# Pacing of the background work lanes between matmul pieces: when the extra half-step of the second lane runs

A Trainium2 kernel in Tile, reviewed for correctness before it was run.

## The reference

~~~python
import jax, jax.numpy as jnp
from jax import lax
import numpy as np
D_MODEL = 4096
BATCH = 1
SEQ = 256
DEPTH = 1
CHUNK = 64
GMLP_BLOCK = 128
GMLP_WIDTH = D_MODEL // 2
GMLP_GROUP_DIM = 128
GMLP_GROUPS = GMLP_WIDTH // GMLP_GROUP_DIM
DN_WIDTH = D_MODEL // 2
DN_HEAD_DIM = 128
DN_HEADS = DN_WIDTH // DN_HEAD_DIM
CONV_WIDTH = 4
NORM_EPS = 1e-6
IN_SIZES = (GMLP_WIDTH, GMLP_WIDTH, GMLP_WIDTH, 3 * DN_WIDTH, DN_WIDTH, DN_HEADS, DN_HEADS, D_MODEL, D_MODEL)
N_IN_COLS = 3 * GMLP_WIDTH + 4 * DN_WIDTH + 2 * DN_HEADS + 2 * D_MODEL
kernel_name = "hybrid_gmlp_gated_deltanet_trunk"
def rms_norm(x, g):
    xf = x.astype(jnp.float32)
    y = xf * lax.rsqrt(jnp.mean(xf * xf, axis=-1, keepdims=True) + NORM_EPS)
    return (y * g.astype(jnp.float32)).astype(x.dtype)
def layer_norm(x, g, b):
    xf = x.astype(jnp.float32)
    mu = jnp.mean(xf, axis=-1, keepdims=True)
    xc = xf - mu
    y = xc * lax.rsqrt(jnp.mean(xc * xc, axis=-1, keepdims=True) + NORM_EPS)
    return (y * g.astype(jnp.float32) + b.astype(jnp.float32)).astype(x.dtype)
def l2_normalize(x):
    return x * lax.rsqrt(jnp.sum(x * x, axis=-1, keepdims=True) + NORM_EPS)
def split_columns(proj):
    parts, start = [], 0
    for size in IN_SIZES:
        parts.append(proj[..., start:start + size])
        start += size
    return parts
def causal_depthwise_conv(x, w):
    c = x.shape[-1]
    return lax.conv_general_dilated(
        x, w[:, None, :], window_strides=(1,), padding=[(CONV_WIDTH - 1, 0)],
        dimension_numbers=("NWC", "WIO", "NWC"), feature_group_count=c)
def gmlp_spatial_gating(u, v, ln_g, ln_b, w_s, b_s):
    bsz, seq, _ = u.shape
    nb = seq // GMLP_BLOCK
    v = layer_norm(v, ln_g, ln_b)
    chunk_id = jnp.arange(GMLP_BLOCK) // CHUNK
    mask = chunk_id[None, :] <= chunk_id[:, None]
    ws = jnp.where(mask[None], w_s, jnp.zeros((), w_s.dtype))
    vb = v.reshape(bsz, nb, GMLP_BLOCK, GMLP_GROUPS, GMLP_GROUP_DIM)
    mixed = jnp.einsum("gpq,bnqgc->bnpgc", ws, vb) + b_s.T[None, None, :, :, None]
    return u * mixed.reshape(bsz, seq, GMLP_WIDTH)
def to_chunks(t):
    bsz, seq = t.shape[0], t.shape[1]
    t = t.reshape(bsz, seq // CHUNK, CHUNK, *t.shape[2:])
    return jnp.moveaxis(t, 2, 3)
def gated_delta_rule(q, k, v, beta, g):
    bsz, seq, nh, dk = q.shape
    dv = v.shape[-1]
    qc, kc, vc = to_chunks(q), to_chunks(k), to_chunks(v)
    bc, gcum = to_chunks(beta), jnp.cumsum(to_chunks(g), axis=-1)
    idx = jnp.arange(CHUNK)
    incl = idx[:, None] >= idx[None, :]
    strict = idx[:, None] > idx[None, :]
    decay = jnp.exp(jnp.where(incl, gcum[..., :, None] - gcum[..., None, :], -jnp.inf))
    kk = jnp.einsum("bnhid,bnhjd->bnhij", kc, kc)
    lmat = jnp.where(strict, bc[..., :, None] * kk * decay, 0.0)
    gam = jnp.exp(gcum)
    rhs = jnp.concatenate([bc[..., None] * vc, (bc * gam)[..., None] * kc], axis=-1)
    sol = lax.linalg.triangular_solve(jnp.eye(CHUNK, dtype=jnp.float32) + lmat, rhs,
                                      left_side=True, lower=True, unit_diagonal=True)
    u_new, k_cum = sol[..., :dv], sol[..., dv:]
    aqk = jnp.einsum("bnhid,bnhjd->bnhij", qc, kc) * decay
    q_dec = qc * gam[..., None]
    k_dec = kc * jnp.exp(gcum[..., -1:] - gcum)[..., None]
    g_end = gam[..., -1]
    def step(state, inp):
        u_i, kcum_i, aqk_i, qd_i, kd_i, ge_i = inp
        w = u_i - jnp.einsum("bhcd,bhde->bhce", kcum_i, state)
        o = jnp.einsum("bhcd,bhde->bhce", qd_i, state) + jnp.einsum("bhij,bhje->bhie", aqk_i, w)
        state = ge_i[..., None, None] * state + jnp.einsum("bhcd,bhce->bhde", kd_i, w)
        return state, o
    xs = tuple(jnp.moveaxis(t, 1, 0) for t in (u_new, k_cum, aqk, q_dec, k_dec, g_end))
    state0 = jnp.zeros((bsz, nh, dk, dv), jnp.float32)
    _, o = lax.scan(step, state0, xs)
    o = jnp.swapaxes(jnp.moveaxis(o, 0, 1), 2, 3)
    return o.reshape(bsz, seq, nh, dv)
def setup_inputs(seed: int = 0) -> dict:
    key = jax.random.key(seed)
    ks = jax.random.split(key, 20)
    f32 = jnp.float32
    nrm = lambda k, shape, scale: jax.random.normal(k, shape, f32) * scale
    x = nrm(ks[0], (BATCH, SEQ, D_MODEL), 1.0)
    norm_g = 1.0 + nrm(ks[1], (DEPTH, D_MODEL), 0.02)
    w_in = nrm(ks[2], (DEPTH, D_MODEL, N_IN_COLS), D_MODEL ** -0.5)
    conv_w = nrm(ks[3], (DEPTH, CONV_WIDTH, 3 * DN_WIDTH), CONV_WIDTH ** -0.5)
    a_log = jnp.log(jax.random.uniform(ks[4], (DEPTH, DN_HEADS), f32, 1.0, 16.0))
    dt = jnp.exp(jax.random.uniform(ks[5], (DEPTH, DN_HEADS), f32, np.log(1e-3), np.log(1e-1)))
    dt_bias = dt + jnp.log(-jnp.expm1(-dt))
    dn_norm_g = 1.0 + nrm(ks[6], (DEPTH, DN_HEAD_DIM), 0.02)
    ln_g = 1.0 + nrm(ks[7], (DEPTH, GMLP_WIDTH), 0.02)
    ln_b = nrm(ks[8], (DEPTH, GMLP_WIDTH), 0.02)
    w_s = nrm(ks[9], (DEPTH, GMLP_GROUPS, GMLP_BLOCK, GMLP_BLOCK), GMLP_BLOCK ** -0.5)
    b_s = 1.0 + nrm(ks[10], (DEPTH, GMLP_GROUPS, GMLP_BLOCK), 0.1)
    w_br_gmlp = nrm(ks[11], (DEPTH, GMLP_WIDTH, D_MODEL), GMLP_WIDTH ** -0.5)
    w_br_dn = nrm(ks[12], (DEPTH, DN_WIDTH, D_MODEL), DN_WIDTH ** -0.5)
    w_out = nrm(ks[13], (DEPTH, D_MODEL, D_MODEL), D_MODEL ** -0.5)
    final_g = 1.0 + nrm(ks[14], (D_MODEL,), 0.02)
    return {"x": x, "norm_g": norm_g, "w_in": w_in, "conv_w": conv_w, "a_log": a_log,
            "dt_bias": dt_bias, "dn_norm_g": dn_norm_g, "ln_g": ln_g, "ln_b": ln_b,
            "w_s": w_s, "b_s": b_s, "w_br_gmlp": w_br_gmlp, "w_br_dn": w_br_dn,
            "w_out": w_out, "final_g": final_g}
def reference(x, norm_g, w_in, conv_w, a_log, dt_bias, dn_norm_g, ln_g, ln_b, w_s, b_s,
              w_br_gmlp, w_br_dn, w_out, final_g):
    bsz, seq, _ = x.shape
    for l in range(DEPTH):
        h = rms_norm(x, norm_g[l])
        proj = h @ w_in[l]
        u_pre, v_pre, z_gm, qkv_pre, z_dn, b_pre, a_pre, gate_gm, gate_dn = split_columns(proj)
        y_gm = gmlp_spatial_gating(jax.nn.gelu(u_pre, approximate=False),
                                   jax.nn.gelu(v_pre, approximate=False),
                                   ln_g[l], ln_b[l], w_s[l], b_s[l])
        y_gm = (y_gm * jax.nn.silu(z_gm)) @ w_br_gmlp[l]
        qkv = jax.nn.silu(causal_depthwise_conv(qkv_pre, conv_w[l]))
        hs = (bsz, seq, DN_HEADS, DN_HEAD_DIM)
        q = l2_normalize(qkv[..., :DN_WIDTH].reshape(hs).astype(jnp.float32)) * (DN_HEAD_DIM ** -0.5)
        k = l2_normalize(qkv[..., DN_WIDTH:2 * DN_WIDTH].reshape(hs).astype(jnp.float32))
        v = qkv[..., 2 * DN_WIDTH:].reshape(hs).astype(jnp.float32)
        beta = jax.nn.sigmoid(b_pre.astype(jnp.float32))
        g = -jnp.exp(a_log[l].astype(jnp.float32)) * jax.nn.softplus(
            a_pre.astype(jnp.float32) + dt_bias[l].astype(jnp.float32))
        o = gated_delta_rule(q, k, v, beta, g)
        o = rms_norm(o, dn_norm_g[l]).astype(x.dtype).reshape(bsz, seq, DN_WIDTH)
        y_dn = (o * jax.nn.silu(z_dn)) @ w_br_dn[l]
        merged = jax.nn.sigmoid(gate_gm) * y_gm + jax.nn.sigmoid(gate_dn) * y_dn
        x = x + merged @ w_out[l]
    return rms_norm(x, final_g)
_first_inputs = setup_inputs
def setup_inputs(seed=0):
    import zlib
    import numpy as np
    out = dict(_first_inputs(seed))
    spreads = {}
    factors = {'norm_g': 4.131,
     'dn_norm_g': 8.0,
     'ln_g': 8.0,
     'ln_b': 8.0,
     'b_s': 2.962,
     'final_g': 2.784}
    for name, (base, spread) in spreads.items():
        noise = np.random.default_rng([zlib.crc32(name.encode()), seed]).standard_normal(out[name].shape)
        drawn = base * np.exp(spread * noise) if base else spread * noise
        out[name] = __import__('jax').numpy.asarray(drawn.astype(out[name].dtype))
    for name, factor in factors.items():
        out[name] = (out[name] * factor).astype(out[name].dtype)
    return out
_narrow_inputs = setup_inputs
def setup_inputs(seed=0):
    out = dict(_narrow_inputs(seed))
    wider = {'dn_norm_g': 8.32, 'ln_g': 3.78, 'ln_b': 3.86, 'final_g': 3.13}
    for name, times in wider.items():
        mean = out[name].mean()
        out[name] = (mean + times * (out[name] - mean)).astype(out[name].dtype)
    return out
_drawn_inputs = setup_inputs
def setup_inputs(seed=0):
    import zlib
    import numpy as np
    out = dict(_drawn_inputs(seed))
    spreads = {}
    factors = {}
    for name, (base, spread) in spreads.items():
        noise = np.random.default_rng([zlib.crc32(name.encode()), seed]).standard_normal(out[name].shape)
        drawn = base * np.exp(spread * noise) if base else spread * noise
        out[name] = __import__('jax').numpy.asarray(drawn.astype(out[name].dtype))
    for name, factor in factors.items():
        out[name] = (out[name] * factor).astype(out[name].dtype)
    return out
~~~

## The kernel before

This version passed the check below.

Parts that the change does not touch are left out, as marked.

~~~python
from contextlib import ExitStack
import numpy as np
import concourse.bass as bass
import concourse.tile as tile
from concourse import mybir
from concourse._compat import with_exitstack
F32 = mybir.dt.float32
F32R = mybir.dt.float32r
AF = mybir.ActivationFunctionType
ALU = mybir.AluOpType
AX = mybir.AxisListType
PSUM = bass.MemoryType.PSUM
DRAM = bass.MemoryType.DRAM
P = 128
S = 256
D = 4096
KT = D // P
W = D // 2
NC = 512
EPS = 1e-6
U0, V0, ZG0, Q0, K0, VV0, ZD0, BA0, GG0, GD0 = (
    0, 2048, 4096, 6144, 8192, 10240, 12288, 14336, 14368, 18464)
KPD = 2
LEAD = 3
BLK = 64
SUB = 32
TAIL = 5
WARM = 9
EDGE = 96
RIM = 120
XRAW = 3
SEVEN = (1, 3, 4, 6, 8, 9, 11, 13)
SEVEN_B = (4, 6, 8, 11, 13)
# ... lines 34 to 46 left out
def trunk(ctx, tc, t):
    nc = tc.nc
    V, A, T, G = nc.vector, nc.scalar, nc.tensor, nc.gpsimd
    cst = ctx.enter_context(tc.tile_pool(name="cst", bufs=1))
    wp = ctx.enter_context(tc.tile_pool(name="wp", bufs=4))
    rim = ctx.enter_context(tc.tile_pool(name="rim", bufs=1, side="right"))
    phx = ExitStack()
    xtp = phx.enter_context(tc.tile_pool(name="xtp", bufs=1))
    dr = ctx.enter_context(tc.tile_pool(name="dr", bufs=1, space=DRAM))
    pm = ctx.enter_context(tc.tile_pool(name="pm", bufs=6, space=PSUM))
    ps = ctx.enter_context(tc.tile_pool(name="ps", bufs=2, space=PSUM))
    def bank():
        return ps.tile([P, 512], F32, name="side")
    ng = cst.tile([P, KT], F32, name="ng")
    warm = cst.tile([P, 1], F32, name="warm")
    V.memset(warm, 0.0)
    A.copy(warm, warm)
    wz = wp.tile([P, KPD, NC], F32R, name="wl")[:, 0]
# ... lines 65 to 68 left out
    xs = [xtp.tile([P, 2, 4, S], F32R, name=f"xs{k}") for k in range(KT // 4)]
    ident = cst.tile([P, P], F32, name="ident")
    upr = cst.tile([P, P], F32, name="upr")
    low = cst.tile([P, P], F32, name="low")
    edge = cst.tile([P, EDGE], F32, name="edge")
    V.memset(edge, 0.0)
    V.memset(rim.tile([P, RIM], F32, name="rim"), 0.0)
    half = cst.tile([P, 8], F32, name="half")
    rstd = cst.tile([P, 2], F32, name="rstd")
    dng = cst.tile([P, P], F32, name="dng")
    alog = cst.tile([P, 16], F32, name="alog")
    dtb = cst.tile([P, 16], F32, name="dtb")
    beta = cst.tile([P, 2, 16], F32, name="beta")
    gl = cst.tile([P, 2, 16], F32, name="gl")
    glh = cst.tile([P, 2, 16], F32R, name="glh")
    gll = cst.tile([P, 2, 16], F32R, name="gll")
    gam = cst.tile([P, 16], F32, name="gam")
    kdec = cst.tile([P, 16], F32, name="kdec")
    ygs = [dr.tile([P, 4, S], F32, name=f"ygs{c}") for c in range(4)]
    yds = [dr.tile([P, 4, S], F32, name=f"yds{c}") for c in range(4)]
    pres = {(q, g): dr.tile([S + 3, NC], F32, name=f"pre{q}{g}") for q in "kqv" for g in range(4)}
    sgs = [dr.tile([P, 2, NC], F32, name=f"sgs{c}") for c in range(16)]
# ... lines 91 to 94 left out
    def rs(out, in_, n):
        G.tensor_tensor(out=out, in0=in_, in1=half[:, 0:n], op=ALU.pow)
    lanes = [[], [], []]
    wait = [0, 0, 0]
    def step(only=(0, 1, 2)):
        for i, q in enumerate(lanes):
            if i not in only:
                continue
            if wait[i] > 0:
# ... lines 104 to 112 left out
    def drain(only=None):
        while any(q for i, q in enumerate(lanes) if only is None or i in only):
            step()
    def done_by():
# ... lines 117 to 133 left out
    def fetch(job, k, apart=False):
        raw = wp.tile([P, KPD, NC], F32, name="raw", bufs=5)
# ... lines 136 to 142 left out
    def split0(raw):
        h = wp.tile([P, KPD, NC], F32R, name="wh")
        l = wp.tile([P, KPD, NC], F32R, name="wl")
# ... lines 146 to 151 left out
    def split(raw, end=False):
        pool, tag = (pd, "e") if end else (wp, "")
        h = pool.tile([P, KPD, NC], F32R, name="wh" + tag, bufs=TAIL if end else 4)
        l = pool.tile([P, KPD, NC], F32R, name="wl" + tag, bufs=TAIL if end else 4)
# ... lines 156 to 169 left out
    def block_acc(acc, names):
        apart = ("P6", "P7") if nblk[0] % 2 == 0 else ("P3", "P8")
        for n in names:
            acc[n] = bank() if n in apart else pm.tile([P, 512], F32, name="acc")
    def spare():
        return bank() if nblk[0] % 2 == 0 else pm.tile([P, 512], F32, name="acc")
# ... lines 176 to 178 left out
    def quad_mms(p, h, l, acc):
# ... lines 180 to 193 left out
        for name, (xh, xl), i in work:
            job.left[name] -= 1
            f, e = name not in job.begun, job.left[name] == 0
            job.begun.add(name)
            T.matmul(acc[name], lhsT=xh, rhs=h[:, i], start=f, stop=False)
# ... lines 199 to 218 left out
    def quad_split(p, raw):
        r0, r1 = raw
        if p.kind == "a":
            pool, n = p.job.ext
            t12 = pool.tile([P, 2, NC], F32, name="tt", bufs=n)
            t34 = pool.tile([P, 2, NC], F32, name="tt", bufs=n)
            V.tensor_tensor(out=t12[:, 0], in0=r0[:, 0], in1=r0[:, 1], op=ALU.add)
            V.tensor_tensor(out=t12[:, 1], in0=t12[:, 0], in1=r1[:, 0], op=ALU.subtract)
            h = psv.tile([P, 1, NC], F32R, name="s2", bufs=4)
            l = psv.tile([P, 1, NC], F32R, name="s2", bufs=4)
            cut(h, l, r0[:, 1:2])
            V.tensor_tensor(out=t34[:, 0], in0=r0[:, 1], in1=t12[:, 1], op=ALU.subtract)
            V.tensor_tensor(out=t34[:, 1], in0=r1[:, 1], in1=t12[:, 1], op=ALU.subtract)
            p.job.tt[p.k] = t12, t34
            return h, l
        h = wp.tile([P, KPD, NC], F32R, name="wh")
        l = wp.tile([P, KPD, NC], F32R, name="wl")
        cut(h, l, {"b": lambda: p.job.tt[p.k][0], "d": lambda: p.job.tt.pop(p.k)[1],
                   "c": lambda: r1, "n0": lambda: r0, "n1": lambda: r1}[p.kind]())
        return h, l
    def stream():
        pieces = []
        for j in jobs:
            if isinstance(j, Block):
                pieces += block_pieces(j)
            else:
                for k in range(0, j.nk, KPD):
                    pieces.append(Piece(j, k, "std", [(j, k)], k == 0, k + KPD == j.nk, [(j, k)]))
        order = []
        for p in pieces:
            order += [r for r in p.raws if r not in order[-2:]]
        raws, home, sp, acc, late = {}, {}, {}, None, []
        room = {"wp": 5, "x": XRAW}
        state = dict(got=0, made=0, pairs=0, mm=0, half=False)
        def get(upto):
            while state["got"] < min(upto, len(order)):
                n = state["got"]
                j, k = order[n]
                quad = isinstance(j, Block)
                more = quad and j.ext[0] is px
                where = "wp" if room["wp"] else "x" if room["x"] and more else None
                if where is None:
                    return
                if n > 3:
                    first_x(n)
                room[where] -= 1
                home[j, k] = where
                if not quad:
                    raws[j, k] = fetch(j, k, n == 0)
                else:
                    raw = (wp if where == "wp" else px).tile([P, KPD, NC], F32, name="raw",
                                                             bufs=5 if where == "wp" else XRAW)
                    c0, n = j.cols[0], j.cols[1] - j.cols[0]
                    nc.sync.dma_start(out=raw, in_=j.w[k * P:(k + 1) * P, c0:c0 + 2 * n].rearrange(
                        "p (c n) -> p c n", c=2)[:, :, 0:NC])
                    raws[j, k] = raw
                if n < 4:
                    first_x(n)
                state["got"] += 1
        def make():
            p = pieces[state["made"]]
            n = order.index(p.raws[-1])
            get(n + (4 if p.kind == "std" else 4 + (XRAW if p.job.ext[0] is px else 0)))
            if state["made"] == 0:
                sp[0] = split0(raws[p.raws[0]])
            elif p.kind == "std":
                split_x(state["made"])
                sp[state["made"]] = split(raws[p.raws[0]], state["made"] >= len(pieces) - TAIL)
            else:
                sp[state["made"]] = quad_split(p, [raws.get(r) for r in p.raws])
            for r in p.retire:
                raws.pop(r)
                room[home.pop(r)] += 1
            state["made"] += 1
            state["pairs"] += p.kind != "a"
        for c, p in enumerate(pieces):
            while state["made"] < len(pieces) and (
                    state["pairs"] < LEAD + 1 or pieces[state["made"]].kind == "a") and state["made"] <= c + 5:
                make()
            j = p.job
            if p.first:
                if j.before:
                    j.before()
                acc = {} if isinstance(j, Block) else [pm.tile([P, 512], F32, name="acc") for _ in range(2)]
                if isinstance(j, Block):
                    nblk[0] += 1
                    block_acc(acc, ("P8", "P4", "P2", "P3"))
            u = sp.pop(c)
            if isinstance(j, Block):
                if p.kind == "a" and "P1" not in acc:
                    block_acc(acc, ("P1", "P6", "P5", "P7"))
                quad_mms(p, *u, acc)
                j.done(acc, p)
            elif c < len(pieces) - TAIL:
                mms(j, p.k, *u, acc)
                if p.last:
                    j.done(acc)
            else:
                drain()
                mms(j, p.k, *u, acc, (0,))
                late.append((p.k, u))
            state["pairs"] -= p.kind != "a"
            state["mm"] += {"a": 3, "b": 6, "c": 6, "d": 6}.get(p.kind, 12)
            if state["mm"] >= 6 and not state["half"]:
                state["half"] = True
                if not lanes[0]:
                    step((1,))
            if state["mm"] >= 12:
                state["mm"] -= 12
                state["half"] = False
                step()
        j.done(acc, 0)
        for k, u in late:
            mms(j, k, *u, acc, (1,))
        j.done(acc, 1)
    phs, phw = ExitStack(), ExitStack()
    psv = phs.enter_context(tc.tile_pool(name="psv", bufs=1))
    px = phw.enter_context(tc.tile_pool(name="px", bufs=1))
    xraw = {}
    def first_x(i):
        if i < KT // KPD:
            xraw[i] = psv.tile([P, KPD, S], F32, name="s2", bufs=4)
            src = t["xT"][i * KPD * P:(i + 1) * KPD * P, :].rearrange("(k p) s -> p k s", p=P)
            if i == 0:
                nc.scalar.dma_start(out=ng, in_=t["norm_g"])
                nc.scalar.dma_start(out=xraw[i][:, 0], in_=src[:, 0])
                nc.sync.dma_start(out=xraw[i][:, 1], in_=src[:, 1])
            else:
                nc.sync.dma_start(out=xraw[i], in_=src)
    def split_x(i):
        if i < KT // KPD:
            r = xraw.pop(i)
            for kk in range(KPD):
                split_xk(r, kk, i * KPD + kk)
    def split_xk(r, kk, k):
        g = ng[:, k:k + 1]
        h, l = xs[k // 4][:, 0, k % 4], xs[k // 4][:, 1, k % 4]
        A.activation(h, r[:, kk], AF.Copy, scale=g)
        V.scalar_tensor_tensor(out=l, in0=r[:, kk], scalar=g, in1=h.bitcast(F32),
                               op0=ALU.mult, op1=ALU.subtract)
    st = kdec
    def norm_gen():
        yield 12
        xend = xs[KT // 4 - 1][:, 1, 3, S - 1:S].bitcast(F32)
        for m in range(2):
            for c in range(8):
                xt = px.tile([P, NC], F32, name="tt", bufs=3)
                if m == 0 and c < 3:
                    after([xt[:, 0:1]], xend)
                nc.sync.dma_start(out=xt, in_=t["x"][m * P:(m + 1) * P, c * NC:(c + 1) * NC])
                yield
                A.activation(xt, xt, AF.Square, accum_out=st[:, m * 8 + c:m * 8 + c + 1])
        yield
        ss = cst.tile([P, 2], F32, name="ss")
        V.tensor_reduce(out=ss, in_=st.rearrange("p (m c) -> p m c", m=2), axis=AX.X, op=ALU.add)
        V.tensor_scalar(out=ss, in0=ss, scalar1=1.0 / D, scalar2=EPS, op0=ALU.mult, op1=ALU.add)
        rs(rstd, ss, 2)
        yield
    def const_gen():
        yield 4
        zz = px.tile([3, NC], F32, name="zz")
        after([dng[:, 0:1], alog[:, 0:1], dtb[:, 0:1],
               ident[:, 0:1], upr[:, 0:1], low[:, 0:1], zz[:, 0:1]], rstd[:, 1:2])
        nc.sync.dma_start(out=ident, in_=t["ident"])
        nc.sync.dma_start(out=dng, in_=t["dn_norm_g"].partition_broadcast(P))
        yield 2
        nc.sync.dma_start(out=alog, in_=t["a_log"].partition_broadcast(P))
        nc.sync.dma_start(out=dtb, in_=t["dt_bias"].partition_broadcast(P))
        yield 2
        nc.sync.dma_start(out=upr, in_=t["upr"])
        nc.sync.dma_start(out=low, in_=t["low"])
        G.memset(zz, 0.0)
        yield 4
        for p in pres.values():
            nc.sync.dma_start(out=p[0:3], in_=zz)
            yield
    gforms = {q: (psv if q in SEVEN_B else px).tile([P, 2, 4, P], F32R, name=f"gf{q}") for q in SEVEN}
    bforms = {q: gforms[q] for q in SEVEN_B}
    def sums(dst, a):
        V.tensor_tensor(out=dst[:, 0], in0=a[:, 0, 1], in1=a[:, 1, 1], op=ALU.add)
        V.tensor_tensor(out=dst[:, 2], in0=a[:, 0, 0], in1=a[:, 0, 1], op=ALU.subtract)
        V.tensor_tensor(out=dst[:, 1], in0=dst[:, 0], in1=a[:, 0, 0], op=ALU.subtract)
        V.tensor_tensor(out=dst[:, 3], in0=a[:, 1, 0], in1=dst[:, 1], op=ALU.subtract)
    def forms_gen():
        yield 15
        for q in SEVEN:
            x = xs[q // 2]
            k0 = 2 * q % 4
            a = psv.tile([P, 2, 2, P], F32, name="s2", bufs=4)
            f = psv.tile([P, 4, P], F32, name="s2", bufs=4)
            V.tensor_tensor(out=a.rearrange("p k m s -> p k (m s)"), in0=x[:, 0, k0:k0 + 2].bitcast(F32),
                            in1=x[:, 1, k0:k0 + 2].bitcast(F32), op=ALU.add)
            sums(f, a)
            cut(gforms[q][:, 0], gforms[q][:, 1], f)
            yield 2
        have_forms.append(1)
    have_forms = []
    def need_forms():
        while not have_forms:
            step()
    lanes[0].append(norm_gen())
    lanes[1].append(forms_gen())
    lanes[1].append(const_gen())
    phb = ExitStack()
    pb = None
    gm = {}
    def open_b():
        nonlocal pb
        done_by()
        phw.close()
        pb = phb.enter_context(tc.tile_pool(name="pb", bufs=1, reuse_waits="tile"))
        gm["vg"] = [pb.tile([P, W], F32, name=f"vg{m}") for m in range(2)]
        wst = pb.tile([P, 16, P], F32, name="wst")
        gm["vsum"] = pb.tile([P, 8], F32, name="vsum")
        bs = pb.tile([P, 16], F32, name="bs")
        gm.update(wst=wst, bs=bs)
        def gen():
# ... lines 436 to 439 left out
            G.memset(wst[64:P, :, 0:64], 0.0)
        lanes[1].append(gen())
    def done_v(c0):
        def f(acc, p):
# ... lines 444 to 448 left out
            if next(p.job.out, "end") == "end":
                def gen():
# ... lines 451 to 455 left out
                    if c0 == 2:
                        yield from ln_gen()
                lanes[0].append(gen())
        return f
    def ln_gen():
        vg, vsum = gm["vg"], gm["vsum"]
        mu = pb.tile([P, 2], F32, name="mu")
        s2 = pb.tile([P, 8], F32, name="s2")
        V.tensor_reduce(out=mu, in_=vsum.rearrange("p (m c) -> p m c", m=2), axis=AX.X, op=ALU.add)
        V.tensor_scalar(out=mu, in0=mu, scalar1=1.0 / W, scalar2=None, op0=ALU.mult)
        for m in range(2):
            for c in range(4):
                v = vg[m][:, c * NC:(c + 1) * NC]
                V.tensor_scalar(out=v, in0=v, scalar1=mu[:, m:m + 1], scalar2=None, op0=ALU.subtract)
                j = pb.tile([P, NC], F32, name="xt", bufs=3)
                A.activation(j, v, AF.Square, accum_out=s2[:, m * 4 + c:m * 4 + c + 1])
                yield
        r = pb.tile([P, 2], F32, name="r")
        V.tensor_reduce(out=r, in_=s2.rearrange("p (m c) -> p m c", m=2), axis=AX.X, op=ALU.add)
        V.tensor_scalar(out=r, in0=r, scalar1=1.0 / W, scalar2=EPS, op0=ALU.mult, op1=ALU.add)
        r2 = pb.tile([P, 2], F32, name="r2")
        rs(r2, r, 2)
        yield 2
        for c in range(4):
            lng, lnb = (pb.tile([P, NC], F32, name="xt", bufs=3) for _ in range(2))
# ... lines 481 to 488 left out
    def done_uz(c):
        def f(acc, p):
            job = p.job
            if p.first:
                job.u = pb.tile([P, 2, NC], F32, name="gu", bufs=2)
                job.z = pb.tile([P, 2, NC], F32, name="zt", bufs=2)
                job.out = sums_out(acc, p, lambda i, m: (job.z if i else job.u)[:, m])
            if next(job.out, "end") != "end":
                return
            u, z, vg, wst, bs = job.u, job.z, gm["vg"], gm["wst"], gm["bs"]
            def gen():
                for m in range(2):
                    A.activation(u[:, m], u[:, m], AF.Gelu, scale=rstd[:, m:m + 1])
                for m in range(2):
                    A.activation(z[:, m], z[:, m], AF.Silu, scale=rstd[:, m:m + 1])
                yield
                for m in range(2):
                    V.tensor_tensor(out=z[:, m], in0=z[:, m], in1=u[:, m], op=ALU.mult)
                    b = spare()
                    for i in range(4):
                        g = c * 4 + i
                        T.matmul(b[:, i * P:(i + 1) * P], lhsT=wst[:, g], rhs=vg[m][:, g * P:(g + 1) * P],
                                 start=True, stop=True)
                    yield
                    for i in range(4):
                        g = c * 4 + i
                        o = z[:, m, i * P:(i + 1) * P]
                        V.scalar_tensor_tensor(out=o, in0=b[:, i * P:(i + 1) * P], scalar=bs[:, g:g + 1],
                                               in1=o, op0=ALU.add, op1=ALU.mult)
                    yield
                for m in range(2):
                    zm = heads(z[:, m])
                    yield from turn(zm, zm, pb.tile([P, 4, P], F32, name="yt", bufs=2))
                    nc.sync.dma_start(out=ygs[c][:, :, m * P:(m + 1) * P], in_=zm)
            lanes[0].append(gen())
        return f
    def ba_gen():
        w = pq.tile([P, KT, 32], F32, name="tok4", bufs=3)
        nc.sync.dma_start(out=w, in_=t["w_in"][:, BA0:BA0 + 32].rearrange("(k p) c -> p k c", p=P))
        yield 6
        hl = pa.tile([P, KT + 1, 2, 32], F32R, name="big")
        V.memset(hl[:, KT].bitcast(F32), 0.0)
        A.copy(hl[:, 0:KT, 0], w)
        yield
        V.tensor_tensor(out=hl[:, 0:KT, 1], in0=w, in1=hl[:, 0:KT, 0].bitcast(F32), op=ALU.subtract)
        yield 2
        b = bank()
        for k in range(KT):
            T.matmul(b, lhsT=hl[:, k:k + 2].rearrange("p k e c -> p (k e c)"), rhs=xs[k // 4][:, :, k % 4],
                     start=k == 0, stop=k == KT - 1)
            if k % 4 == 3:
                yield
        bt = pa.tile([BLK, 2, S], F32, name="tmp2", bufs=4)
        A.copy(bt, b[0:BLK].rearrange("p (e s) -> p e s", e=2))
        yield 2
        b = bank()
        for m in range(2):
            T.transpose(out=b[:, m * P:m * P + BLK], in_=bt[:, 0, m * P:(m + 1) * P], identity=ident[0:BLK, 0:BLK])
            T.transpose(out=b[:, m * P + BLK:(m + 1) * P], in_=bt[:, 1, m * P:(m + 1) * P],
                        identity=ident[0:BLK, 0:BLK])
        yield
        bv = b[:, 0:S].rearrange("p (m c) -> p m c", m=2)
        ba = pa.tile([P, 2, 32], F32, name="ba")
        A.copy(ba, bv[:, :, 32:64])
        V.tensor_tensor(out=ba, in0=ba, in1=bv[:, :, 64:96], op=ALU.add)
        V.tensor_tensor(out=ba, in0=ba, in1=bv[:, :, 0:32], op=ALU.add)
        z = pa.tile([P, 2, 16], F32, name="z")
        for m in range(2):
            A.activation(beta[:, m], ba[:, m, 0:16], AF.Sigmoid, scale=rstd[:, m:m + 1])
            V.scalar_tensor_tensor(out=z[:, m], in0=ba[:, m, 16:32], scalar=rstd[:, m:m + 1],
                                   in1=dtb, op0=ALU.mult, op1=ALU.add)
        yield
        zp = pa.tile([P, 2, 16], F32, name="zp")
        V.tensor_scalar(out=zp, in0=z, scalar1=0.0, scalar2=None, op0=ALU.max)
        u = pa.tile([P, 2, 16], F32, name="u")
        V.scalar_tensor_tensor(out=u, in0=zp, scalar=-2.0, in1=z, op0=ALU.mult, op1=ALU.add)
        A.activation(u, u, AF.Exp)
        ea = pa.tile([P, 16], F32, name="ea")
        A.activation(ea, alog, AF.Exp)
        yield
        q = pa.tile([P, 2, 16], F32, name="q")
        V.tensor_scalar(out=q, in0=u, scalar1=2.0, scalar2=None, op0=ALU.add)
        V.reciprocal(q, q)
        V.tensor_tensor(out=q, in0=q, in1=u, op=ALU.mult)
        q2 = pa.tile([P, 2, 16], F32, name="q2")
        V.tensor_tensor(out=q2, in0=q, in1=q, op=ALU.mult)
        p = pa.tile([P, 2, 16], F32, name="p")
        V.tensor_scalar(out=p, in0=q2, scalar1=1.0 / 19, scalar2=1.0 / 17, op0=ALU.mult, op1=ALU.add)
        for n in (15, 13, 11, 9, 7, 5, 3, 1):
            V.tensor_tensor(out=p, in0=p, in1=q2, op=ALU.mult)
            V.tensor_scalar(out=p, in0=p, scalar1=1.0 / n, scalar2=None, op0=ALU.add)
        V.tensor_tensor(out=p, in0=p, in1=q, op=ALU.mult)
        V.scalar_tensor_tensor(out=p, in0=p, scalar=2.0, in1=zp, op0=ALU.mult, op1=ALU.add)
        for m in range(2):
            V.scalar_tensor_tensor(out=gl[:, m], in0=p[:, m], scalar=-1.0, in1=ea, op0=ALU.mult, op1=ALU.mult)
        yield
        V.tensor_copy(glh, gl)
        V.tensor_tensor(out=gll, in0=gl, in1=glh.bitcast(F32), op=ALU.subtract)
        b = bank()
        T.matmul(b[:, 0:16], lhsT=upr, rhs=gl[:, 1], start=True, stop=True)
        T.matmul(b[:, 16:32], lhsT=low, rhs=gl[:, 0], start=True, stop=True)
        A.activation(gam, b[:, 0:16], AF.Exp)
        A.activation(kdec, b[:, 16:32], AF.Exp)
        yield
    pha, phq = ExitStack(), ExitStack()
    pa = pq = None
    def open_a():
        nonlocal pa, pq
        done_by()
        phb.close()
        phs.close()
        pa = pha.enter_context(tc.tile_pool(name="pa", bufs=1, side="right", reuse_waits="tile"))
        pq = phq.enter_context(tc.tile_pool(name="pq", bufs=1, side="right", reuse_waits="tile"))
        lowr = pa.tile([P, P], F32R, name="lowr")
        V.tensor_copy(lowr, low)
        kTs["lowr"] = lowr
        lanes[1].append(ba_gen())
    dn_done = [0]
    kTs, qTs, ktk, vtk, zgs = {}, {}, {}, {}, {}
    def tok4():
        return pq.tile([P, 2, NC], F32, name="tok4", bufs=3)
    def tmp2():
        return pa.tile([P, 4, P], F32, name="tmp2", bufs=4)
    def bc(a):
        return a.unsqueeze(2).broadcast_to([P, 4, P])
    def done_conv(kind, g):
        c0 = {"q": 0, "k": W, "v": 2 * W}[kind] + g * NC
        pre = pres[kind, g]
        def f(acc):
            def gen():
                while dn_done[0] < g - 1:
                    yield
                x = (tok4() if kind == "q" else
                     pa.tile([P, 2, NC], F32, name=kind + "tok", bufs=2))
                for m in range(2):
                    A.activation(x[:, m], acc[m], AF.Copy, scale=rstd[:, m:m + 1])
                yield
                G.dma_start(out=pre[3:].rearrange("(m p) c -> p m c", m=2), in_=x)
                yield
                for i in (3, 0, 1, 2):
                    cw = pq.tile([P, NC], F32, name="cw", bufs=2)
                    G.dma_start(out=cw, in_=t["conv_w"][i, c0:c0 + NC].partition_broadcast(P))
                    if i < 3:
                        h = tok4()
                        G.dma_start(out=h, in_=pre[i:i + S].rearrange("(m p) c -> p m c", m=2))
                    yield 2
                    for m in range(2):
                        if i == 3:
                            V.tensor_tensor(out=x[:, m], in0=x[:, m], in1=cw, op=ALU.mult)
                        else:
                            V.tensor_tensor(out=h[:, m], in0=h[:, m], in1=cw, op=ALU.mult)
                            V.tensor_tensor(out=x[:, m], in0=x[:, m], in1=h[:, m], op=ALU.add)
                yield
                A.activation(x, x, AF.Silu)
                if kind == "v":
                    vtk[g] = x
                    return
                ss = pa.tile([P, 2, 4], F32, name="ss" + kind)
                for m in range(2):
                    sq = tmp2()
                    A.activation(sq, heads(x[:, m]), AF.Square)
                    V.tensor_reduce(out=ss[:, m], in_=sq, axis=AX.X, op=ALU.add)
                yield
                sf = ss.rearrange("p m h -> p (m h)")
                V.tensor_scalar(out=sf, in0=sf, scalar1=EPS, scalar2=None, op0=ALU.add)
                r = pa.tile([P, 2, 4], F32, name="r" + kind)
                rf = r.rearrange("p m h -> p (m h)")
                rs(rf, sf, 8)
                if kind == "q":
                    G.tensor_scalar(out=rf, in0=rf, scalar1=float(P) ** -0.5, scalar2=None, op0=ALU.mult)
                yield 2
                xT = pa.tile([P, 4, S], F32, name=kind + "T", bufs=2)
                for m in range(2):
                    V.tensor_tensor(out=heads(x[:, m]), in0=heads(x[:, m]), in1=bc(r[:, m]), op=ALU.mult)
                    yield from turn(xT[:, :, m * P:(m + 1) * P], heads(x[:, m]), tmp2())
                if kind == "k":
                    ktk[g], kTs[g] = x, xT
                else:
                    qTs[g] = xT
                    lanes[1].append(dn_gen(g))
                yield
            lanes[0].append(gen())
        return f
    def done_zd(g):
        def f(acc):
            z = pa.tile([P, 2, 4, P], F32, name="zg", bufs=2)
            zgs[g] = z
            def gen():
                for m in range(2):
                    A.activation(z[:, m], acc[m].rearrange("p (h e) -> p h e", h=4), AF.Silu,
                                 scale=rstd[:, m:m + 1])
                yield
                V.tensor_tensor(out=z.rearrange("p m h e -> p (m h) e"), in0=z.rearrange("p m h e -> p (m h) e"),
                                in1=dng.unsqueeze(1).broadcast_to([P, 8, P]), op=ALU.mult)
                yield
            lanes[0].append(gen())
        return f
    def dn_gen(g):
        kT, qT, kt, vt = kTs.pop(g), qTs.pop(g), ktk.pop(g), vtk.pop(g)
        h0 = g * 4
        bp = beta[:, :, h0:h0 + 4]
        nts, ats = [], []
        nscr = dr.tile([32, SUB, SUB], F32, name="nscr", bufs=2)
        for m in range(2):
            gh = pa.tile([P, 4, P], F32R, name="tmp2", bufs=4)
            gw = pa.tile([P, 4, P], F32R, name="tmp2", bufs=4)
            for dst, src in ((gh, glh), (gw, gll)):
                V.tensor_tensor(out=dst, in0=upr.unsqueeze(1).broadcast_to([P, 4, P]),
                                in1=bc(src.bitcast(F32)[:, m, h0:h0 + 4]), op=ALU.mult)
            yield 2
            b = bank()
            T.matmul(b, lhsT=kTs["lowr"], rhs=gh.rearrange("p h e -> p (h e)"), start=True, stop=False)
            T.matmul(b, lhsT=kTs["lowr"], rhs=gw.rearrange("p h e -> p (h e)"), start=False, stop=True)
# ... lines 702 to 705 left out
            nt = pa.tile([P, 4, P], F32, name=f"nt{m}")
            at = pa.tile([P, 4, P], F32, name=f"at{m}")
# ... lines 708 to 731 left out
        nl = pa.tile([P, SUB, SUB], F32, name="big")
        xs = pa.tile([P, 8, SUB], F32, name="xs")
        tm = pa.tile([P, 8, SUB], F32, name="tm")
# ... lines 735 to 750 left out
        xscr = dr.tile([32, SUB, SUB], F32, name="xscr", bufs=2)
        big = pa.tile([P, 4, 4, P], F32, name="big")
# ... lines 753 to 864 left out
        s2 = pa.tile([P, 2, 4], F32, name="s2")
# ... lines 866 to 871 left out
        r = pa.tile([P, 2, 4], F32, name="r8")
# ... lines 873 to 887 left out
    def done_gate(i):
        def f(acc):
            z = px.tile([P, 2, NC], F32, name="sg", bufs=3)
            def gen():
# ... lines 892 to 894 left out
                nc.sync.dma_start(out=sgs[i], in_=z)
            lanes[0].append(gen())
        return f
    def sums_out(acc, p, z):
# ... lines 899 to 912 left out
    def done_gates(i0):
        def f(acc, p):
            job = p.job
            if p.first:
                job.z = [px.tile([P, 2, NC], F32, name="sg", bufs=3) for _ in range(2)]
                job.out = sums_out(acc, p, lambda c, m: job.z[c][:, m])
            if next(job.out, "end") == "end":
                def gen():
                    for c in range(2):
# ... lines 922 to 924 left out
                        nc.sync.dma_start(out=sgs[i0 + 2 * c], in_=job.z[c])
                lanes[0].append(gen())
        return f
    phc, phy = ExitStack(), ExitStack()
# ... lines 929 to 932 left out
    def open_c():
        nonlocal pc
        phx.close()
        pc = phc.enter_context(tc.tile_pool(name="pc", bufs=1, reuse_waits="tile"))
# ... lines 937 to 940 left out
        for i in range(4):
            ys[i] = pc.tile([P, 2, 4, S], F32R, name=f"ys{i}")
            halves(ys[i], stage[i])
        for i in (4, 5):
            ys[i] = pc.tile([P, 2, 4, S], F32R, name=f"ys{i}")
    def open_c2():
        drain((0,))
        phq.close()
        pc2 = phc2.enter_context(tc.tile_pool(name="pc2", bufs=1, reuse_waits="tile"))
        for i in (6, 7):
            ys[i] = pc2.tile([P, 2, 4, S], F32R, name=f"ys{i}")
        def gen():
            for i in range(4, 7):
                while dn_done[0] < i - 3:
                    yield
                yield from get_y(i)
        lanes[2].append(gen())
    def halves(y, x):
        A.copy(y[:, 0], x)
# ... lines 960 to 966 left out
    def open_y():
        while dn_done[0] < 5 or lanes[2]:
            step()
        drain((0,))
        pha.close()
        py = phy.enter_context(tc.tile_pool(name="py", bufs=1, side="right", reuse_waits="tile"))
        for d in range(8):
            xo[d] = py.tile([P, 2, 4, S], F32R, name=f"xo{d}")
        xo["pool"] = pht.enter_context(tc.tile_pool(name="pyt", bufs=1, side="right", reuse_waits="tile"))
    sig, part = {}, {}
    def sg():
        return pc.tile([P, 2, NC], F32, name="sg", bufs=4)
    def before_br(d, second):
        def f():
            if second and not xo:
                open_y()
            sig[d] = sg()
# ... lines 984 to 988 left out
    def done_br(d, second):
        def f(acc):
            s = sig.pop(d)
            if d == 1 and not second:
                open_c2()
            def gen():
                for m in range(2):
                    V.tensor_tensor(out=s[:, m], in0=acc[m], in1=s[:, m], op=ALU.mult)
                if not second:
                    yield
                    nc.sync.dma_start(out=sgs[2 * d], in_=s)
# ... lines 1000 to 1004 left out
                tt = xo["pool"].tile([P, 2, 4, P], F32, name="tt", bufs=1)
                for m in range(2):
# ... lines 1007 to 1011 left out
                    yield
            lanes[0].append(gen())
        return f
    phd = ExitStack()
    pd = None
    fin = {}
    def open_d():
# ... lines 1019 to 1023 left out
        pd = phd.enter_context(tc.tile_pool(name="pd", bufs=1, reuse_waits="tile"))
        fin["o"] = [pd.tile([P, D], F32, name=f"fo{m}") for m in range(2)]
        fin["s"] = pd.tile([P, P], F32, name="fs")[:, 0:16]
        fin["pre"] = pd.tile([P, P], F32, name="pre")[:, 0:2]
    xin = {}
    def before_out(c):
        def f():
            if c == 0:
                open_d()
            xin[c] = [pd.tile([P, NC], F32, name="xin", bufs=4) for _ in range(2)]
            for m in range(2):
                nc.sync.dma_start(out=xin[c][m], in_=t["x"][m * P:(m + 1) * P, c * NC:(c + 1) * NC])
            fin[c] = pd.tile([P, NC], F32, name="fg", bufs=2)
            nc.sync.dma_start(out=fin[c], in_=t["final_g"][c * NC:(c + 1) * NC].partition_broadcast(P))
        return f
    def done_out(c):
        cs = slice(c * NC, (c + 1) * NC)
        def one(acc, m):
            x = xin[c][m]
            V.tensor_tensor(out=x, in0=acc[m], in1=x, op=ALU.add)
            j = pd.tile([P, NC], F32, name="junk", bufs=1)
            A.activation(j, x, AF.Square, accum_out=fin["s"][:, m * 8 + c:m * 8 + c + 1])
            V.tensor_tensor(out=fin["o"][m][:, cs], in0=x, in1=fin[c], op=ALU.mult)
        def f(acc, only=None):
            if only is not None:
                one(acc, only)
                store(only)
                return
            def gen():
# ... lines 1053 to 1055 left out
                if c == 6:
# ... lines 1057 to 1059 left out
                    V.tensor_scalar(out=pre, in0=pre, scalar1=1.0 / D, scalar2=EPS, op0=ALU.mult, op1=ALU.add)
            lanes[0].append(gen())
        return f
    def store(m):
        ss = pd.tile([P, 1], F32, name="ssf", bufs=2)
        V.scalar_tensor_tensor(out=ss, in0=fin["s"][:, m * 8 + 7:m * 8 + 8], scalar=1.0 / D,
                               in1=fin["pre"][:, m:m + 1], op0=ALU.mult, op1=ALU.add)
        r = pd.tile([P, 1], F32, name="rf", bufs=2)
# ... lines 1068 to 1115 left out
_SHAPES = {
# ... lines 1117 to 1121 left out
def build():
    import concourse.bacc as bacc
    nc = bacc.Bacc("TRN2", target_bir_lowering=False, num_devices=1)
    aps = {n: nc.dram_tensor(n, s, F32, kind="ExternalInput").ap() for n, s in _SHAPES.items()}
    aps["out"] = nc.dram_tensor("out", (S, D), F32, kind="ExternalOutput").ap()
# ... lines 1127 to 1157 left out
~~~

## The change

The kernel interleaves generator "lanes" of side work with the main matmul stream. A half-step for lane 1 used to run only when lane 0 was empty. The change gives lane 1 its extra step on every unit of matmul work once the delta-net phase has opened, and none before that. The aim is to let `ba_gen` and the four `dn_gen` bodies advance about twice as fast beside the convolution work, so that less of the recurrence is left over at the end.

~~~diff
--- before.py
+++ after.py
@@ -320,9 +320,9 @@
             state["pairs"] -= p.kind != "a"
             state["mm"] += {"a": 3, "b": 6, "c": 6, "d": 6}.get(p.kind, 12)
             if state["mm"] >= 6 and not state["half"]:
                 state["half"] = True
-                if not lanes[0]:
+                if begun_a:
                     step((1,))
             if state["mm"] >= 12:
                 state["mm"] -= 12
                 state["half"] = False
@@ -591,10 +591,12 @@
         A.activation(kdec, b[:, 16:32], AF.Exp)
         yield
     pha, phq = ExitStack(), ExitStack()
     pa = pq = None
+    begun_a = []
     def open_a():
         nonlocal pa, pq
+        begun_a.append(1)
         done_by()
         phb.close()
         phs.close()
         pa = pha.enter_context(tc.tile_pool(name="pa", bufs=1, side="right", reuse_waits="tile"))
~~~

## The check

The check is the build for the chip, then a run in the instruction-level simulator with its race detector on. The run must end, and the outputs must be finite and agree with the reference within bounds. The ways it can end:

A. it passes
B. a data race: two accesses to the same memory (SBUF, PSUM or DRAM) that nothing orders, a PSUM bank conflict among them
C. a semaphore race: a wait that different increments can meet, or an increment or clear that is not ordered with a wait and can change what the wait sees
D. deadlock or hang: instructions wait on each other for ever, whether the build finds the cycle, the simulator stops, or the run times out
E. NaN or inf turns up in an output or on the way
F. wrong values: finite, but they differ from the reference by more than the check allows
G. a read of memory that was never written or still holds another tile's data, or an access out of bounds
H. the build refuses the kernel: no space, an operand or instruction that the hardware rules do not allow, or a check of the builder such as low-precision accumulation
I. the chip stops the program with an error

## The review, before the run

The edit changes no operand, tile shape, pool or semaphore. It changes where lane 1's instructions fall in program order. A fault would therefore be a read emitted before its write, a Python lookup before its store, or a new slot cycle.

**Name binding.** `begun_a` is a list bound in `trunk` after `stream` is defined, and only `stream`'s execution reads it. `open_a` appends to the list and does not rebind it. Safe.

**Pace.** A standard piece adds 12 to `state["mm"]`. After `open_a`, each piece runs `step((1,))` and then `step()`, so lane 1 gets two steps to lane 0's one. An empty lane was already reachable through `step()`.

**Before `open_a`, lane 1 is slower.**
- `forms_gen` needs about 15 + 8·2 = 31 steps. `norm_gen` holds lane 0 for about 30, so few half-steps are lost there.
- `need_forms` loops on a full `step()` and therefore terminates.
- Reading `xs` later is safer, and `const_gen`'s `after(..., rstd[:, 1:2])` still follows the `rstd` write.
- `zz` must be taken from `px` before `phw.close()`. `open_b` calls `done_by()` first. Its body is not shown, but it likely finishes the lanes.
- The `wst`/`bs` load goes into lane 1 at `open_b`. Its first reader is a `done_uz` generator, after two V blocks of about 31 steps each. That is ample for a handful of yields.

**After `open_a`, lane 1 is faster.**
- `ba_gen` reads `rstd`, `dtb`, `alog`, `ident` and `xs`, all emitted earlier. `beta`, `glh`, `gll`, `gam` and `kdec` are consumed by `dn_gen`, which is behind it in the same FIFO.
- `dn_gen(g)` pops `kTs`, `qTs`, `ktk` and `vtk`. It is appended only at the end of the q convolution. The old code could start it in the same `step()`, since lane 1 is visited after lane 0. By then `ba_gen` (about 24 steps) is long finished, so q must already be last in its group.
- `ktok`, `vtok`, `kT` and `qT` have two buffers. They are guarded by `while dn_done[0] < g - 1`, which faster progress only satisfies sooner.
- `open_y` and the lane 2 loader test `dn_done`, so earlier completion is harmless.
- `xtp` closes in `open_c`, long after `ba_gen` ends.

**Least trusted: `zgs[g]`.** `done_zd` stores the tile at job end, and a lane 0 generator writes it; the consumer is in a hidden part of `dn_gen`. If zd directly follows q, its callback comes 16 pieces after q's. The q generator needs about 18–20 pieces, so `dn_gen` starts around then and zd's two steps run next. `dn_gen` reads the gate near its end, after the solve and the chunk recurrence. Even at double pace that should be tens of pieces later. A job order that delays zd would make this unsafe, and that order is not shown.

**Slots.** After `open_a`, lanes 0 and 1 share `tmp2` (4). Faster lane 1 steps shorten `tmp2` holds across lane 0 steps, which likely helps. The opposite risk is two lane 1 steps inside one `turn`. The visible code takes `gh` and `gw` and then one bank per stage. `tok4` (3) serves `w`, one `x` and a transient `h`, which fits.

**Races, semaphores, PSUM.** Tile derives the orderings from the new program order, same-bank accesses included. Each `bank()` is a whole PSUM bank, so no accumulation group clears the bits of another `bank()` tile; the Trainium skill's page "PSUM — Partial Sum Buffer" gives the clear's reach as one bank. SBUF pool sizes do not depend on pacing. The arithmetic is unchanged.

Chances: A 77%, B 2%, C 1%, D 8%, E 1%, F 2%, G 5%, H 3%, I 1%.

Forecast: A

## The result

The version passed the check.

## An earlier try

An earlier version of this change read memory that it had not written, or went out of bounds:

~~~text
RuntimeError: Attempt to read data for sbuf tensor rstd_107 (id: 23) accessed memory that's uninitialized
~~~

From that version to this one:

~~~diff
--- before.py
+++ after.py
@@ -315,19 +315,20 @@
                     j.done(acc)
             else:
                 drain()
                 mms(j, p.k, *u, acc, (0,))
                 late.append((p.k, u))
             state["pairs"] -= p.kind != "a"
             state["mm"] += {"a": 3, "b": 6, "c": 6, "d": 6}.get(p.kind, 12)
             if state["mm"] >= 6 and not state["half"]:
                 state["half"] = True
-                step((1,))
+                if begun_a:
+                    step((1,))
             if state["mm"] >= 12:
                 state["mm"] -= 12
                 state["half"] = False
                 step()
         j.done(acc, 0)
         for k, u in late:
             mms(j, k, *u, acc, (1,))
         j.done(acc, 1)
     phs, phw = ExitStack(), ExitStack()
@@ -585,20 +586,22 @@
         V.tensor_tensor(out=gll, in0=gl, in1=glh.bitcast(F32), op=ALU.subtract)
         b = bank()
         T.matmul(b[:, 0:16], lhsT=upr, rhs=gl[:, 1], start=True, stop=True)
         T.matmul(b[:, 16:32], lhsT=low, rhs=gl[:, 0], start=True, stop=True)
         A.activation(gam, b[:, 0:16], AF.Exp)
         A.activation(kdec, b[:, 16:32], AF.Exp)
         yield
     pha, phq = ExitStack(), ExitStack()
     pa = pq = None
+    begun_a = []
     def open_a():
         nonlocal pa, pq
+        begun_a.append(1)
         done_by()
         phb.close()
         phs.close()
         pa = pha.enter_context(tc.tile_pool(name="pa", bufs=1, side="right", reuse_waits="tile"))
         pq = phq.enter_context(tc.tile_pool(name="pq", bufs=1, side="right", reuse_waits="tile"))
         lowr = pa.tile([P, P], F32R, name="lowr")
         V.tensor_copy(lowr, low)
         kTs["lowr"] = lowr
         lanes[1].append(ba_gen())
~~~

## Which parts matter

Each of these was run through the same check:

- the change without its part at lines 324 to 324 (from `if not lanes[0]:`) of the kernel before: passed the check

## Why

The change moves only the lane 1 half-step, so the question is whether any read in one lane now comes, in program order, before the write it needs in another lane. Ordering between engines is derived from that program order. A read emitted before the first write of its bytes is ordered as "read, then write", and it sees bytes never written.

**`rstd`, the place that decides.** `norm_gen`, first in lane 0, writes it with `rs(rstd, ss, 2)`. In lane 1, `const_gen` follows `forms_gen` and names it in `after([...], rstd[:, 1:2])`. No wait ties the two lanes together; only their pace does.
- Lane 0 spends about 12 + 16 + 1 = 29 steps before `rs(rstd, ss, 2)`.
- Lane 1 spends about 15 for `yield 15`, then 8·2 = 16 for the eight entries of `SEVEN`, then 4 for `yield 4`: about 35 steps.
- At equal pace the write is emitted about six steps before the read. The exact cost of a yield lies in lines left out, so these are estimates.

The earlier try ran `step((1,))` without a condition. A standard piece adds 12 to `state["mm"]`, which passes both thresholds, so lane 1 got two steps per piece and lane 0 one. Thirty-five lane 1 steps then take about 18 pieces, while lane 0 needs about 29. The tool reported `Attempt to read data for sbuf tensor rstd_107 (id: 23) accessed memory that's uninitialized`. The body of `after` is not shown; among the visible readers, `const_gen` is the one that fits, since the other early ones are generators queued behind `norm_gen` in lane 0.

The present version differs from that try only by `if begun_a:` and the list behind it, and it passes. `begun_a` stays empty until `open_a`, so before then, in the code shown, lane 1 moves only with a full `step()`. The version before the change kept the same pace there by another condition: `if not lanes[0]:` gave lane 1 no half-step while `norm_gen` was still queued.

**After `open_a`.** `begun_a.append(1)` stands before `done_by()`, which does no harm: the half-step is issued only in the loop of `stream`, not in `drain`. `ba_gen` enters lane 1 here and `dn_gen` joins the same list behind it, so `beta`, `glh` and `gll` are written ahead of their use at any pace. `kTs`, `qTs`, `ktk` and `vtk` are popped by a generator appended only where the q convolution ends. `kdec` serves as scratch in `norm_gen` (`st = kdec`) and is rewritten late in `ba_gen`; the reduction that reads the scratch stands before `rs(rstd, ss, 2)`.

**Slots.** Faster lane 1 steps change how `tmp2` (four slots) is shared with lane 0. The build found no cycle.

**The run with a part left out.** Keeping `if not lanes[0]:` with the rest of the change passes. `begun_a` is then never read, so this shows the list to be harmless and says nothing about the new guard.

**Not settled.** The read of `zgs` and most of `dn_gen` are left out. Before `open_a` lane 1 can be slower than it was, so what it writes for lane 0, such as `wst` and `bs` for `done_uz`, can come later; that margin is not counted here. The pass shows that this order holds for this job list, not how many steps of margin remain there. Whether lane 1 would still come late enough with one or two yields removed before `after` was not run.

## On a chip

The check says nothing of time, which is the aim of the change. The Trainium skill's page "TensorE: Matmul & The Clock Gate" ties the array's clock to recent activity, so a new spacing of the side work among the matmuls could change speed either way. No run on a chip is shown.

## The review in hindsight

The forecast was right. The deciding step was splitting the run at `open_a`: before it lane 1 can only be slower, so "`const_gen`'s `after(..., rstd[:, 1:2])` still follows the `rstd` write"; after it, `ba_gen` and `dn_gen` share one queue.

That step holds without a count, because the version before passed and lane 1 gains no step on lane 0 there. The review did not give the margin: the 31 steps of `forms_gen` plus the `yield 4` in `const_gen`, set against the roughly 29 steps of `norm_gen` before `rs(rstd, ss, 2)`. Finishing the sum gives a margin of about six steps, and shows that doubling lane 1's pace there would reverse the order. The earlier try failed on exactly that tensor.

The review put least trust in `zgs[g]`. Its reader is in lines left out, so the doubt was fair. The double use of `kdec` through `st = kdec` was not mentioned; it proved harmless.

## What to carry to other kernels

When a change alters how fast one queue of generated work advances against another, list every tensor written in one queue and read in the other, and count the steps each needs to reach its access. A pair held apart only by pace is an order by accident: in the earlier try, doubling one lane's steps put a read of `rstd` ahead of its write. Derived synchronisation does not help there, because it follows the order in which the code emits the accesses.
